# A change to a kernel

A Trainium2 kernel in raw Bass. Each change is traced through the code before it is run; then its result is given, and at the end why.

## The inputs

From the reference program:

~~~python
D_MODEL = 1024
BATCH = 1
SEQ = 512
DEPTH = 1
N_MOD = 6
EPS = 1e-6
GM_CHUNK = 128
GM_HEAD = 128
GM_GROUPS = D_MODEL // GM_HEAD
GM_WIDTH = GM_GROUPS * GM_HEAD
SSM_INNER = 2 * D_MODEL
SSM_HEAD_DIM = 64
SSM_HEADS = SSM_INNER // SSM_HEAD_DIM
SSM_GROUPS = 8
SSM_STATE = 128
SSM_CONV = 4
SSM_CHUNK = 128
CONV_DIM = SSM_INNER + 2 * SSM_GROUPS * SSM_STATE
D_FF = 4 * D_MODEL
IN_SIZES = (GM_WIDTH, GM_WIDTH, SSM_INNER, CONV_DIM, SSM_HEADS, D_MODEL, D_MODEL)
IN_WIDTH = sum(IN_SIZES)
CHUNK = 64
D_MIX = D_MODEL
D_POOL = D_MIX // 2
POOL_WINDOWS = (2, 4, 8, 16)
N_POOL_GROUPS = len(POOL_WINDOWS)
POOL_GROUP = D_POOL // N_POOL_GROUPS
D_RWKV = D_MIX - D_POOL
RWKV_HEAD = 64
N_RWKV_HEADS = D_RWKV // RWKV_HEAD
DECAY_LORA = 64
AAA_LORA = 64
D_SHIFT = 3 * D_RWKV + DECAY_LORA + AAA_LORA
D_IN = 2 * D_POOL + D_SHIFT + D_RWKV
NORM_EPS = 1e-6
GN_EPS = 64e-5
_drawn_inputs = setup_inputs
def setup_inputs(seed=0):
    out = dict(first_inputs(seed))
    for name, value in second_inputs(seed + 1).items():
        if name != "x":
            out[name + "_2"] = value
    return out
def setup_inputs(seed=0):
    import zlib
    import numpy as np
    out = dict(_drawn_inputs(seed))
    spreads = {}
    factors = {'b_mod': 2.683,
     'gm_norm_w': 8.0,
     'gm_bs': 3.859,
     'conv_b': 8.0,
     'd_skip': 5.315,
     'ssm_norm_w': 5.3,
     'pool_scale_2': 3.527,
     'a0_2': 3.133,
     'k_k_2': 6.323,
     'gn_gain_2': 3.035,
     'gn_bias_2': 7.32}
    for name, (base, spread) in spreads.items():
        noise = np.random.default_rng([zlib.crc32(name.encode()), seed]).standard_normal(out[name].shape)
        drawn = base * np.exp(spread * noise) if base else spread * noise
        out[name] = jnp.asarray(drawn.astype(out[name].dtype))
    for name, factor in factors.items():
        out[name] = (out[name] * factor).astype(out[name].dtype)
    return out
~~~

## The kernel

This version passes the check below. Parts that the changes do not touch are left out, as marked.

~~~python
from contextlib import ExitStack
import concourse.bass as bass
from concourse import mybir
F32 = mybir.dt.float32
F32R = mybir.dt.float32r
BF16 = mybir.dt.bfloat16
U8 = mybir.dt.uint8
ALU = mybir.AluOpType
ACTF = mybir.ActivationFunctionType
P = 128
EM05 = 0.6065306597126334
T = 512
NC = 4
D = 1024
KT = 8
NEG = -1.0e30
DONE = object()
# ... lines 18 to 25 left out
K7 = (0, 1, 2, 4, 5, 6, 3)
REST = 4
def build_program(nc, A, out, blocks):
# ... lines 29 to 31 left out
    def sem(name):
        return ctx.enter_context(nc.semaphore(name))
# ... lines 34 to 52 left out
    small = sb("small", [P, 64])
# ... lines 54 to 57 left out
    Hh = sb("Hh", [P, KT, T], F32R)
    Hl = sb("Hl", [P, KT, T], F32R)
    tmp = [sb(f"tmp{i}", [P, T]) for i in range(3)]
    acc = sb("acc", [P, T])
    rb = sb("rb", [P, T])
    EPS, GEPS, EPS2, warm = small[:, 0:1], small[:, 1:2], small[:, 2:3], small[:, 60:61]
# ... lines 64 to 81 left out
    sqb = region(82, *((f"sqb{i}", [P, T]) for i in range(8)))
    nrm = region(68, *((f"nrm{i}", [P, T]) for i in range(2)))
    wsT, wraw = region(74, ("wsT", [P, KT, P]), ("wraw", [P, KT, P]))
    GA, = region(82, ("GA", [P, KT, T]))
    GB, = region(32, ("GB", [P, KT, T]))
    R2h, R2l = region(48, ("R2h", [P, KT, T], F32R), ("R2l", [P, KT, T], F32R))
    YBh, YBl = region(0, ("YBh", [P, 16, T], F32R), ("YBl", [P, 16, T], F32R))
# ... lines 89 to 94 left out
    names2 = [("KR0", [P, 2, T]), ("KR1", [P, 2, T]), ("bt0", [P, T]), ("bt1", [P, T]),
              ("kt0", [P, T]), ("kt1", [P, T]), ("VT", [P, T]), ("Vn", [P, T]), ("Bn", [P, T]), ("Kn", [P, T]),
# ... lines 97 to 109 stand in the diff
    WSG, WA, WCS, WIP, WK = (Z[f"wk{i}"] for i in range(5))
    WKK, WR = acc, rb
# ... lines 112 to 114 left out
    PS = ctx.enter_context(nc.psum_tensor("PS", [P, 8, T], F32))
    BK = [PS[:, i, :] for i in range(8)]
# ... lines 117 to 119 left out
    def put(fill, tile, at, name, ap, n):
        fill.append((pr[tile][at:at + n, :], ap))
        where[name] = (tile, at)
        return at + n
    at = 0
    for name, ap, n in (("c", vec("c"), 8), ("b_mod", vec("b_mod"), 48), ("conv_b", vec("conv_b"), 32),
                        ("gm_norm_w", vec("gm_norm_w"), 8), ("ssm_norm_w", vec("ssm_norm_w"), 16),
                        ("final_norm_w", vec1("final_norm_w"), 8), ("norm_gain_2", vec("norm_gain_2"), 8)):
        at = put(fill1, 1, at, name, ap, n)
    put(fill2, 0, 0, "conv_w", A["conv_w"].rearrange("a k (n p) -> (a k n) p", p=P), 128)
    at = 0
    for name, ap, n in (("pool_scale_2", vec("pool_scale_2"), 4), ("shift_mu_2", vec("shift_mu_2"), 13),
# ... lines 132 to 136 left out
        at = put(fill2, 2, at, name, ap, n)
    rC = at
    def colr(name, m, n):
        tile, r0 = where[name]
        return (pcA, pcB, pcC)[tile][:, r0 + m:r0 + m + n]
    def col(name, m):
        return colr(name, m, 1)
# ... lines 144 to 193 left out
    s_dve, s_act, s_pool = sem("s_dve_own"), sem("s_act_own"), sem("s_pool_own")
    s_pt, s_pc = sem("s_par_turned"), sem("s_par_cols")
# ... lines 196 to 211 left out
    s_spread, s_nb, s_hfree = sem("s_spread"), sem("s_nb"), sem("s_h_free")
    s_relu, s_f2 = sem("s_relu"), sem("s_relu2")
# ... lines 214 to 221 stand in the diff
    s_id, s_gr, s_gc, s_avc, s_avd = (sem(n) for n in ("s_id", "s_gram", "s_gcopy", "s_av_act", "s_av_dve"))
# ... lines 223 to 225 left out
    s_gm, s_gmd, s_gs, s_gn = (sem(n) for n in ("s_gm", "s_gmd", "s_gs", "s_gn"))
    s_gt, s_pu, s_pg, s_pm, s_py = (sem(n) for n in ("s_gt", "s_pool_u", "s_pool_g", "s_pool_m", "s_pool_y"))
    s_xo, s_xg, s_o8 = sem("s_xo"), sem("s_xg"), sem("s_o8")
    s_ott, s_ot, s_od, s_out = sem("s_out_turned"), sem("s_ot_act"), sem("s_ot_dve"), sem("s_out")
    ring, freed_by = {}, [(s_xt0, 8)] * 3
    def turn(name, sm, value, bank=None):
        b = len(ring) % 3 if bank is None else bank
        ring[name] = (BK[b], *freed_by[b])
# ... lines 234 to 326 left out
    DT, AA, CU, NCU, EC, WE, EL, SC = (dts[:, i, :] for i in range(8))
# ... lines 328 to 396 left out
    def pool_program(pool):
# ... lines 398 to 420 left out
        own = 0
# ... lines 422 to 454 left out
            m2(pool.tensor_copy(Z["id64"][64 * i:64 * i + 64, :], ident[64 * i:64 * i + 64, 64 * i:64 * i + 64]))
# ... lines 456 to 467 left out
        mt = Z["mt"]
# ... lines 469 to 486 left out
        for m8, base, step, mult in ((M_LO, -1, -1, 1), (M_SU, -1, 1, -1), (M_U, 0, 1, -1)):
# ... lines 488 to 496 left out
    def pe_program(pe):
        side, main = [iter(())], [iter(())]
# ... lines 499 to 504 left out
        def gemm(name, xh, xl, base=None, at=(), order=None, free=False):
            bank, fs, fv = ring[name]
            pe.wait_ge(fs, fv)
            first, end = tile0[name], last_tile(name)
            for t in range(first, end):
                s = t % 3
                kt = tiles[t].shape[1]
                pe.wait_ge(s_whi, t + 1)
                pe.wait_ge(s_wlo, t + 1)
                for k in (order or range(kt)):
                    kk = (t - first) * KT + k
                    at_k = order.index(k) if order else kk
                    if base is not None:
                        pe.wait_ge(s_hi, base + at_k + 1)
                        pe.wait_ge(s_lo, base + at_k + 1)
                    pe.matmul(bank[:, :], whi[s][:, k, :], xh[:, kk, :], start=kk == 0, stop=False)
                    pe.matmul(bank[:, :], whi[s][:, k, :], xl[:, kk, :], start=False, stop=False)
                    last = pe.matmul(bank[:, :], wlo[s][:, k, :], xh[:, kk, :], start=False,
                                     stop=t == end - 1 and k == (order or range(kt))[-1])
                    if k == (order or range(kt))[-1]:
                        last.then_inc(s_tile, 1)
                    elif free:
                        last.then_inc(s_hfree, 1)
                    if k in at:
                        step()
            return bank
# ... lines 531 to 734 left out
        ALL = range(KT)
# ... lines 736 to 849 left out
        bd = Z["bd"]
# ... lines 851 to 853 left out
        def low_rank(f, q, name):
            bank, fs, fv = ring[(name, f)]
# ... lines 856 to 858 left out
        def head_sums(name, src):
            bank, fs, fv = ring[name]
            pe.wait_ge(fs, fv)
            pe.matmul(bank[:, :], bd[:, :], src[:, :], start=True, stop=True).then_inc(s_hs, 1)
        def pooled(m):
            bank, fs, fv = ring[("pm", m)]
            pe.wait_ge(fs, fv)
# ... lines 866 to 890 stand in the diff
        QUADS = [(par, h) for par in range(2) for h in range(2)]
        def rwkv(f):
            KR, bt, kt = Z[f"KR{f % 2}"], Z[f"bt{f % 2}"], Z[f"kt{f % 2}"]
            Vn, Bn, Kn, KA, QG = (Z[n] for n in ("Vn", "Bn", "Kn", "KA", "QG"))
            Ln, Xx, Tt, AU, RB, RK, Ww = (Z[n] for n in ("Ln", "Xx", "Tt", "AU", "RB", "RK", "Ww"))
            Pb, Sb, CS, Rp, I64, YT = (Z[n] for n in ("Pb", "Sb", "CS", "Rp", "id64", "YT"))
# ... lines 897 to 923 left out
            pe.wait_ge(s_shift, shiftn[("v2", f)])
            pe.wait_ge(s_gs, 2 * f)
# ... lines 926 to 997 left out
                                   start=False, stop=True)
# ... lines 999 to 1004 stand in the diff
                    pe.wait_ge(s_pe, 2 * f + 1)
# ... lines 1006 to 1019 left out
                if c == 3:
                    for j in range(4):
                        for par, h in QUADS:
# ... lines 1023 to 1028 stand in the diff
                j, par = divmod(c, 2)
                ms = pe.matmul(BK[5 + par][:, j * 64:(j + 1) * 64], Sb[:, c, :], Rp[:, c, :], start=False, stop=c >= 6,
                               skip_group_check=True)
            ms.then_inc(s_y, 1)
            yield
# ... lines 1034 to 1042 stand in the diff
        for f in range(4):
            main[0] = prep(f)
            for n, m in WINDOWS[f]:
                if (n, m) == ("k", 0):
# ... lines 1047 to 1057 stand in the diff
        t = tile0[("o8", 0)]
        s = t % 3
        pe.wait_ge(s_whi, t + 1)
        pe.wait_ge(s_wlo, t + 1)
        pe.wait_ge(s_hi, B_Y + 8)
        pe.wait_ge(s_lo, B_Y + 8)
        for m in range(6):
            bank, fs, fv = ring[("o8", m)]
            pe.wait_ge(fs, fv)
            pe.matmul(bank[:, :], whi[s][:, m, :], Hh[:, 7, :], start=True, stop=False)
            pe.matmul(bank[:, :], whi[s][:, m, :], Hl[:, 7, :], start=False, stop=False)
            last = pe.matmul(bank[:, :], wlo[s][:, m, :], Hh[:, 7, :], start=False, stop=True)
# ... lines 1070 to 1077 left out
        pe.wait_ge(s_gn, 4)
# ... lines 1079 to 1082 left out
        bank, fs, fv = ring[("sums", 3)]
# ... lines 1084 to 1094 left out
    def act_program(act):
        side, main = [iter(())], [iter(())]
# ... lines 1097 to 1192 left out
        def conv(q):
# ... lines 1194 to 1196 left out
            for k in range(KT):
# ... lines 1198 to 1202 left out
                if k == 1:
# ... lines 1204 to 1207 left out
                    act.activation(a[:, :], bank[:, :], ACTF.Identity, scale=cw(3, tile),
                                   bias=col("conv_b", tile)).then_inc(s_ca, 1)
# ... lines 1210 to 1224 left out
        def ssd(g):
            def decays(c, i):
# ... lines 1227 to 1233 left out
                for h in (2 * i, 2 * i + 1):
                    cc = c * 32 + g * 4 + h
                    e = act.activation(dec[n % 2][:, h * 128:(h + 1) * 128], BK[3][:, h * 128:(h + 1) * 128], ACTF.Exp,
                                       bias=NCU[:, cc:cc + 1])
# ... lines 1238 to 1265 left out
        main[0] = after([("z", 0), ("z", 1)], conv, gate_z)
# ... lines 1267 to 1366 left out
        act.wait_ge(s_pc, 3)
        act.activation(warm, EPS, ACTF.Sqrt).then_inc(s_act, 1)
        act.wait_ge(s_sums, 1)
        act.activation(small[:, 24:28], ring[("sums", 0)][0][:, 0:4], ACTF.Sqrt, bias=EPS,
                       scale=1.0 / D).then_inc(s_sqrt, 1)
        for m in range(KT):
# ... lines 1373 to 1375 left out
            act.activation(Hh[:, m, :], tmp[m % 3][:, :], ACTF.Identity, bias=modc[:, 24 + m:25 + m]).then_inc(s_hi, 1)
        for f in range(2):
            for m in range(16):
# ... lines 1379 to 1382 left out
                if i >= 3:
                    act.wait_ge(s_lo, B_FF + i - 2)
                else:
                    act.wait_ge(s_lo, B_H2 + 8)
# ... lines 1387 to 1390 left out
                act.activation(YBh[:, m, :], q[:, :], ACTF.Copy).then_inc(s_hi, 1)
            for m in range(KT):
                slot(("f2", 8 * f + m))
                if f == 1:
                    act.wait_ge(s_xt, 16 + m + 1)
                    for i, to in enumerate((acc, rb)):
                        scale = 1.0 if i == 0 else col("final_norm_w", m)
                        if m == 0:
                            b = to
                        else:
                            n = 2 * (m - 1) + i
                            b = tmp[n % 3]
                            act.wait_ge(s_acc, 6 + max(n - 2, 0)) if n >= 3 else act.wait_ge(s_lo, B_FF + 32)
                        act.activation(b[:, :], XT[:, m, :], ACTF.Square, scale=scale).then_inc(s_sq, 1)
        act.activation(warm, EPS, ACTF.Sqrt).then_inc(s_act, 1)
        act.wait_ge(s_x2, 1)
        act.activation(small[:, 28:32], small[:, 28:32], ACTF.Sqrt, bias=EPS2, scale=1.0 / D).then_inc(s_sqrt, 1)
# ... lines 1408 to 1413 stand in the diff
                act.wait_ge(s_tile, last_tile(("f2", 15)))
            act.activation(Hh[:, m, :], tmp[m % 3][:, :], ACTF.Copy).then_inc(s_hi, 1)
            if m == 1:
                act.wait_ge(s_spread, 3)
                act.activation(Z["YT"][:, :], ring[("spread", 2)][0][:, :], ACTF.Copy).then_inc(s_xr, 1)
        def pad_in(name):
            bank = bank_of(name)
            act.wait_ge(*pad_free(name))
# ... lines 1422 to 1446 stand in the diff
                if f > 0 and s == 0:
# ... lines 1448 to 1454 stand in the diff
                    act.activation(fx[:, 8:16], fx[:, 0:8], ACTF.Exp, scale=-L).then_inc(s_dx, 1)
                    act.wait_ge(s_cs, 3 * f + 2)
                    act.activation(fx[:, 16:24], c8(WCS[:, :])[:, :, 63], ACTF.Exp, scale=-L).then_inc(s_dx, 1)
                if s == late + 5:
                    act.activation(WIP[:, :], WCS[:, :], ACTF.Exp, scale=L).then_inc(s_dx, 1)
                if s == late + 6:
                    act.wait_ge(s_cs, 3 * f + 3)
# ... lines 1462 to 1470 stand in the diff
                if s == 16:
# ... lines 1472 to 1483 stand in the diff
            if i == 0:
                act.wait_ge(s_y, f)
            act.activation(dst, BK[7][:, :], ACTF.Copy).then_inc(s_nat, 1)
        def rwkv(f):
# ... lines 1488 to 1491 left out
            act.activation(c8(Z["Xx"][:, :]), Z["id64"][:, :].unsqueeze(1).to_broadcast([P, 8, 64]),
                           ACTF.Copy).then_inc(s_id, 1)
# ... lines 1494 to 1499 left out
            act.activation(KA[0:64, :, :, 1, :], BK[5][0:64, :].rearrange("p (j h v) -> p j h v", j=4, h=2),
                           ACTF.Copy).then_inc(s_avc, 1)
            act.wait_ge(s_nt, 4 * f + 2)
            act.activation(KA[:, :, :, 0, :], BK[7][:, :].rearrange("p (j h k) -> p j h k", j=4, h=2),
                           ACTF.Copy).then_inc(s_nat, 1)
            yield
# ... lines 1506 to 1513 stand in the diff
                act.activation(Z["Tt"][:, :].rearrange("p (a t) -> p a t", a=2), PS[:, 5:7, 0:256],
                               ACTF.Copy).then_inc(s_ww, 1)
# ... lines 1516 to 1521 left out
            act.activation(QG[0:64, :, :, :, :].rearrange("p h j a t -> p h (j a t)"), PS[0:64, 3:5, :],
                           ACTF.Copy).then_inc(s_qa, 1)
# ... lines 1524 to 1526 left out
            for h in range(2):
                hs = slice(64 * h, 64 * h + 64)
                e = act.activation(Pb[hs, :, hs].rearrange("p (j a) t -> p a j t", a=2), pair(3)[hs, :, :, :], ACTF.Copy)
# ... lines 1530 to 1535 stand in the diff
                    for h in range(2):
                        hs = slice(64 * h, 64 * h + 64)
                        e = act.activation(Sb[hs, 1:5, hs], CS[hs, 1:5, :], ACTF.Copy)
# ... lines 1539 to 1541 left out
            for h in range(2):
# ... lines 1543 to 1548 stand in the diff
                act.wait_ge(s_x2, 9)
# ... lines 1550 to 1559 stand in the diff
        for f in range(4):
            main[0] = prep(f)
            for n, m in WINDOWS[f]:
                tile_steps((n + "2", m), KT)
            drain()
# ... lines 1565 to 1576 stand in the diff
        y_hi(7)
        slot(("o8", 0))
        for m in range(KT):
            act.wait_ge(s_xo, 6 + m + 1)
            if m == 0:
                act.activation(acc[:, :], XT[:, 0, :], ACTF.Square).then_inc(s_sq, 1)
            else:
                if m >= 4:
                    act.wait_ge(s_acc, 18 + m - 3)
                act.activation(tmp[m % 3][:, :], XT[:, m, :], ACTF.Square).then_inc(s_sq, 1)
            act.wait_ge(s_sq, 24 + m + 1)
            act.activation(XT[:, m, :], XT[:, m, :], ACTF.Copy, scale=col("final_gain_2", m)).then_inc(s_xg, 1)
        act.activation(warm, EPS, ACTF.Sqrt).then_inc(s_act, 1)
        act.wait_ge(s_sums, 4)
        act.activation(small[:, 24:28], ring[("sums", 3)][0][:, 0:4], ACTF.Sqrt, bias=EPS,
                       scale=1.0 / D).then_inc(s_sqrt, 1)
        act.wait_ge(s_rstd, 5)
        for c in range(NC):
            act.wait_ge(s_ott, c + 1)
            act.activation(OT[:, c, 0:512], BK[3 + c][:, :], ACTF.Copy, scale=small[:, 24 + c:25 + c]).then_inc(s_ot, 1)
    def dve_program(v):
        side, main = [iter(())], [iter(())]
        nown = 0
        def own(ins):
            nonlocal nown
            ins.then_inc(s_dve, 1)
            nown += 1
# ... lines 1604 to 1626 left out
        def split_lo(dst, src, hi):
            return v.tensor_tensor(dst, src, hi.bitcast(F32), ALU.subtract)
# ... lines 1629 to 1852 left out
        def tile_steps(name, n, at=4):
# ... lines 1854 to 1863 left out
        main[0] = after([("z", 0), ("z", 1)], conv, gate_z)
# ... lines 1865 to 1972 left out
        def norm_splits(n, scale, bias):
            bank = ring[("spread", n)][0]
            v.wait_ge(s_spread, n + 1)
            for m in range(KT + 1):
# ... lines 1977 to 1982 left out
                if m > 0:
                    j = m - 1
                    v.wait_ge(s_hi, (B_H2, B_H3)[n] + j + 1)
                    if bias is None:
                        split_lo(Hl[:, j, :], tmp[j % 3][:, :], Hh[:, j, :]).then_inc(s_lo, 1)
                    else:
                        v.scalar_tensor_tensor(out=Hl[:, j, :], in0=tmp[j % 3][:, :], scalar=bias(j),
                                               in1=Hh[:, j, :].bitcast(F32), op0=ALU.add,
                                               op1=ALU.subtract).then_inc(s_lo, 1)
        v.wait_ge(s_sqrt, 1)
        v.reciprocal(small[:, 24:28], small[:, 24:28]).then_inc(s_rstd, 1)
        v.wait_ge(s_xt, 8)
        norm_splits(0, lambda m: opc[:, 8 + m:9 + m], lambda m: modc[:, 24 + m:25 + m])
        for f in range(2):
            for m in range(16):
# ... lines 1998 to 2002 left out
                v.wait_ge(s_hi, B_FF + i + 1)
                split_lo(YBl[:, m, :], q[:, :], YBh[:, m, :]).then_inc(s_lo, 1)
            for m in range(KT):
                slot(("f2", 8 * f + m))
                bank = bank_of(("f2", 8 * f + m))
                v.scalar_tensor_tensor(out=XT[:, m, :], in0=bank[:, :], scalar=modc[:, 40 + m:41 + m], in1=XT[:, m, :],
                                       op0=ALU.mult, op1=ALU.add).then_inc(s_xt, 1)
                if f == 1 and 0 < m < 7:
                    for i, to in enumerate((acc, rb)):
                        n = 2 * (m - 1) + i
                        add_square(to, tmp[n % 3], 8 + 2 * m + i + 1, 6 + n + 1)
        sc4 = lambda i: small[:, 24 + 4 * i:28 + 4 * i]
        own(v.tensor_tensor(opc[:, 0:8], colr("final_norm_w", 0, 8), colr("norm_gain_2", 0, 8), ALU.mult))
        v.wait_ge(s_dve, nown)
        v.wait_ge(s_sums, 2)
        v.tensor_copy(sc4(1), ring[("sums", 1)][0][:, 0:4]).then_inc(s_rstd, 1)
        v.wait_ge(s_rstd, 2)
        v.wait_ge(s_sums, 3)
        v.scalar_tensor_tensor(out=sc4(1), in0=sc4(1), scalar=1e-6, in1=ring[("sums", 2)][0][:, 0:4], op0=ALU.mult,
                               op1=ALU.add).then_inc(s_x2, 1)
        v.wait_ge(s_sqrt, 2)
        v.reciprocal(sc4(1), sc4(1)).then_inc(s_rstd, 1)
        v.wait_ge(s_sqrt, 3)
        v.reciprocal(sc4(0), sc4(0)).then_inc(s_rstd, 1)
        v.wait_ge(s_xt, 24)
        norm_splits(1, lambda m: opc[:, m:m + 1], None)
        def x_scaled(m):
# ... lines 2030 to 2036 stand in the diff
            v.wait_ge(s_pad, padn[name])
            if shiftn[name] > 1:
                v.wait_ge(s_shift, shiftn[name] - 1)
            own(v.tensor_tensor(d[:, :], b[:, 15:T + 15], b[:, 16:], ALU.subtract))
            v.wait_ge(s_dve, nown)
            v.scalar_tensor_tensor(out=dst[:, :], in0=d[:, :], scalar=col("shift_mu_2", tile), in1=b[:, 16:],
                                   op0=ALU.mult, op1=ALU.add).then_inc(s_shift, 1)
        def prep(f):
# ... lines 2045 to 2051 stand in the diff
                if s == late + 2:
# ... lines 2053 to 2058 stand in the diff
                    v.tensor_copy(fx[:, 0:8], fy[:, :, 31]).then_inc(s_cs, 1)
                    v.wait_ge(s_cs, 3 * f + 1)
                    v.tensor_tensor(fy, fy, fx[:, 0:8].unsqueeze(2).to_broadcast([P, 8, 64]), ALU.subtract).then_inc(s_cs, 1)
                if s == late + 4:
                    v.wait_ge(s_cs, 3 * f + 2)
                    v.tensor_tensor(WSG[:, :], WCS[:, :], WSG[:, :], ALU.subtract).then_inc(s_cs, 1)
# ... lines 2065 to 2143 stand in the diff
        def rwkv(f):
# ... lines 2145 to 2150 stand in the diff
            v.wait_ge(s_id, f + 1)
            v.wait_ge(s_m2, N_MSK)
            v.wait_ge(s_y, f)
            own(masked(Xx, MX[0], grams[:, :, :, 0, :]))
# ... lines 2155 to 2173 stand in the diff
                yield
            v.wait_ge(s_q, f + 1)
# ... lines 2176 to 2180 left out
            v.tensor_tensor(CS[:, 1:9, :].rearrange("p (j a) t -> p a j t", a=2), pair(5),
                            fx[:, 24:32].rearrange("p (j a) -> p a j", a=2).unsqueeze(3).to_broadcast([P, 2, 4, 64]),
# ... lines 2183 to 2188 stand in the diff
                v.scalar_tensor_tensor(out=CS[:, c + 1, :], in0=BK[7][:, 0:64], scalar=fx[:, 24 + c:25 + c],
                                       in1=CS[:, c + 1, :], op0=ALU.mult, op1=ALU.add).then_inc(s_sc, 1)
                if c == 2:
                    v.wait_ge(s_p, 3 * f + 3)
                    v.tensor_tensor(Z["Rp"][:, :, :].rearrange("p (j a) t -> p a j t", a=2), pair(3),
# ... lines 2194 to 2218 stand in the diff
        def pool_sum(m, i):
            b, *others = pool_pads(m)
            src = b if i == 0 else others[(i - 1) % 2]
            n = 1 << i
            if i == 0:
                v.wait_ge(s_pad, padn[("ua2", m)])
                v.wait_ge(s_shift, shiftn[("v2", min(m + 1, 3))])
            else:
                v.wait_ge(s_dve, nown)
            own(v.tensor_tensor(others[i % 2][:, 16:], src[:, 16:], src[:, 16 - n:T + 16 - n], ALU.add))
        def pool_mean(m):
            b, *others = pool_pads(m)
            src, n, q = others[m % 2], 2 << m, WKK
            v.wait_ge(s_dve, nown)
# ... lines 2233 to 2236 left out
            v.wait_ge(s_dve, nown)
            own(v.tensor_tensor(q[:, 0:n - 1], src[:, 16:16 + n - 1], Z["rc"][:, 0:n - 1], ALU.mult))
            v.wait_ge(s_dve, nown)
            v.tensor_tensor(q[:, 0:n - 1], q[:, 0:n - 1], b[:, 16:16 + n - 1], ALU.subtract).then_inc(s_pu, 1)
        def pool_y(m):
# ... lines 2242 to 2248 stand in the diff
            for n, m in WINDOWS[f]:
                tile_steps((n + "2", m), KT)
# ... lines 2251 to 2262 stand in the diff
            v.wait_ge(s_x2, m + 2)
            v.tensor_tensor(XT[:, m, :], XT[:, m, :], bank[:, :], ALU.add).then_inc(s_xo, 1)
        drain()
        y_lo(7, 7)
        slot(("o8", 0))
        for m in range(KT):
            if m < 6:
# ... lines 2270 to 2273 left out
                bank = ring[("o8", m)][0]
# ... lines 2275 to 2277 left out
            v.tensor_tensor(XT[:, m, :], XT[:, m, :], bank[:, :], ALU.add).then_inc(s_xo, 1)
# ... lines 2279 to 2281 left out
        v.reciprocal(small[:, 24:28], small[:, 24:28]).then_inc(s_rstd, 1)
# ... lines 2283 to 2318 left out
~~~

## The check

Each version is built for the chip and then run in the instruction-level simulator with its race detector on. The run must end, and the outputs must be finite and agree with the reference within bounds. A version can fail by a data race, a semaphore race, a deadlock, NaN or inf, wrong values, a read of memory that it has not written, or a refusal by the build. The simulator fills memory that was never written with NaN and refuses most reads of bytes that still belong to an earlier tile. The race detector takes semaphore waits and drains, with what follows from them, as order. Queue order serves between TensorE's matmuls and transposes, except in the row-tile case below; on another engine it does not order a compute instruction's write after an earlier compute instruction's read, whatever the distance. It also counts as data races, when nothing orders them, two engines on one PSUM bank and 32-partition quadrant, reads included; two matmuls from different row tiles of one tiling mode into one bank and quadrant; and two Pool instructions in which different Q7 cores both read or both write the same 16 partitions, the cores being counted from each operand's start partition. A wait on an engine's compute instruction covers its earlier compute instructions. Most reads of SBUF or PSUM bytes last written under another tensor's name are refused, padding included.

## Change 1, to the kernel above

~~~diff
--- before.py
+++ after.py
@@ -97,13 +97,13 @@
               ("KA", [P, 4, 2, 2, 64]), ("QG", [P, 2, 4, 2, 64]), ("Rp", [P, 8, 64])]
     names2 += [(n, [P, T]) for n in ("Xx", "Tt", "Ww")]
     names2 += [(f"wk{i}", [P, T]) for i in range(5)]
-    names2 += [("Y", [P, KT, T]), ("YT", [P, T]), ("GT", [P, T]), ("BO0", [P, T]), ("BO1", [P, T])]
+    names2 += [("Y", [P, KT, T]), ("YT", [P, T]), ("GQ", [P, T]), ("BO0", [P, T]), ("BO1", [P, T])]
     names2 += [("LR", [P, T]), ("WU", [P, T]), ("PW", [P, T])]
     names2 += [("Pb", [P, 8, P]), ("Sb", [P, 8, P]), ("CS", [P, 9, 64])]
     names2 += [(n, [P, T]) for n in ("Ln", "AU", "RB", "RK")]
     names2 += [(f"pad{i}", [P, T + 16]) for i in range(3)]
     names2 += [("bd", [P, P]), ("fx0", [P, 32]), ("fx1", [P, 32]),
-               ("rc", [P, 16]), ("omka", [P, 4]), ("mt", [P, P]), ("id64", [P, 64]), ("rs", [P, T])]
+               ("rc", [P, 16]), ("omka", [P, 4]), ("kah", [P, 4]), ("hwa", [P, 8]), ("mt", [P, P]), ("id64", [P, 64]), ("rs", [P, T])]
     names2 += [(f"msk{i}", [P, 64], U8) for i in range(9)]
     Z = {n[0]: t for n, t in zip(names2, region(0, *names2))}
     Y = Z["Y"]
@@ -214,8 +214,9 @@
     s_hi, s_lo = sem("s_split_hi"), sem("s_split_lo")
     B_YA, B_B2, B_B1, B_MX, B_H2, B_FF, B_H3, B_Y = 8, 16, 24, 32, 40, 48, 80, 88
     s_m2, s_xr, s_x2 = sem("s_masks"), sem("s_x_row"), sem("s_x2")
-    s_pad, s_shift, s_lr = sem("s_pad"), sem("s_shift"), s_act
+    s_pad, s_shift, s_lr = sem("s_pad"), sem("s_shift"), sem("s_lr_tanh")
     s_dw, s_sgm, s_cs, s_dx, s_ip = sem("s_dw"), sem("s_sigm"), sem("s_cs"), sem("s_decay_exp"), sem("s_fx")
+    s_half = sem("s_half_cols")
     s_kk, s_kq, s_hs, s_ks, s_keys = sem("s_kk"), sem("s_kq"), sem("s_hsum"), sem("s_ksqrt"), sem("s_keys")
     s_rec, s_bo = sem("s_rec"), sem("s_bonus")
     s_nt, s_nat = sem("s_nt"), sem("s_nat")
@@ -866,25 +867,25 @@
             pe.wait_ge(s_pu, m + 1)
             pe.matmul(bank[:, :], Z["PW"][:, m * 128:(m + 1) * 128], WKK[:, :], start=True, stop=True).then_inc(s_pm, 1)
         def prep(f):
-            late = 10 if f == 0 else 0
+            late, apart = (10, 2) if f == 0 else (0, 4)
             for s in range(8 * len(WINDOWS[f])):
                 if s == late:
                     if f == 0:
                         pe.wait_ge(s_par2, N_W2)
-                        pe.wait_ge(s_lr, 3)
+                        pe.wait_ge(s_lr, 1)
                     low_rank(f, 0, "dw")
-                if s == late + 2:
+                if s == late + apart:
                     low_rank(f, 64, "da")
-                if s == (13 if f else 18):
+                if s == (15 if f else 14):
                     pe.wait_ge(s_kq, f + 1)
                     pe.wait_ge(s_m2, N_BD)
                     head_sums(("hk", f), tmp[1])
-                if s == (31 if f else 39):
+                if s == (33 if f else 37):
                     pe.wait_ge(s_rec, f + 1)
                     head_sums(("hv", f), WR)
                 if s == 8 and f > 1:
                     pooled(f - 2)
-                if s == 50:
+                if f == 3 and s == 44:
                     pooled(2)
                 yield
         HALF = [slice(0, 64), slice(64, 128)]
@@ -999,6 +1000,8 @@
             ms.then_inc(s_p, 1)
             yield
             yield
+            if f in (1, 2):
+                yield
             for c in range(1, 7):
                 if c == 1:
                     pe.wait_ge(s_pv, f + 1)
@@ -1023,6 +1026,7 @@
                             pe.matmul(BK[5 + par][HALF[h], j * 64:(j + 1) * 64], QG[HALF[par], h, j, 1, :],
                                       mat(RB, par, h, j), start=False, stop=False, skip_group_check=True)
                 yield
+            yield
             pe.wait_ge(s_sb, 2 * f + 2)
             pe.wait_ge(s_pe, 2 * f + 2)
             for c in range(1, 8):
@@ -1034,9 +1038,10 @@
             pe.wait_ge(s_yc, f + 1)
             pe.matmul(BK[7][:, :], bd[:, :], YT[:, :], start=True, stop=True).then_inc(s_gm, 1)
             yield
+            yield
             pe.wait_ge(s_gs, 2 * f + 1)
             pe.wait_ge(s_gmd, f + 1)
-            pe.matmul(BK[7][:, :], bd[:, :], Ww[:, :], start=True, stop=True).then_inc(s_gm, 1)
+            pe.matmul(BK[7][:, :], bd[:, :], Z["GQ"][:, :], start=True, stop=True).then_inc(s_gm, 1)
             yield
             yield
         gemm_two((("lr", 0), ("k2", 0)), Hh, Hl, B_H3)
@@ -1047,11 +1052,14 @@
                     for _ in ALL:
                         step()
                 else:
-                    gemm((n + "2", m), Hh, Hl, None, ALL)
+                    gemm((n + "2", m), Hh, Hl, None, ALL, free=(n, m) == ("ga", 3))
             drain()
             side[0] = rwkv(f)
         step()
-        pooled(3)
+        def last_pooled():
+            yield
+            pooled(3)
+        main[0] = last_pooled()
         for m in range(6):
             gemm(("o7", m), Hh, Hl, B_Y, ALL, K7)
         drain()
@@ -1408,6 +1416,7 @@
         act.wait_ge(s_sums, 2)
         act.activation(small[:, 24:28], ring[("sums", 1)][0][:, 0:4], ACTF.Sqrt, bias=EPS,
                        scale=1.0 / D).then_inc(s_sqrt, 1)
+        act.activation(small[:, 61:62], EPS, ACTF.Tanh)
         for m in range(KT):
             act.wait_ge(s_nb, 8 + m + 1)
             if m == 0:
@@ -1422,25 +1431,29 @@
             act.activation(pad_of(name)[:, 16:], bank[:, :], ACTF.Copy).then_inc(s_pad, 1)
         def gate_a(m):
             bank = bank_of(("ga2", m))
-            act.wait_ge(s_py, m)
-            act.activation(tmp[2][:, :], bank[:, :], ACTF.Silu).then_inc(s_pg, 1)
+            act.activation(Y[:, m, :], bank[:, :], ACTF.Silu).then_inc(s_pg, 1)
         def gate_b(m):
             bank = bank_of(("gb2", m))
-            act.wait_ge(s_gn, m)
-            act.activation(Z["GT"][:, :], bank[:, :], ACTF.Silu).then_inc(s_gt, 1)
+            act.activation(Y[:, 4 + m, :], bank[:, :], ACTF.Silu).then_inc(s_gt, 1)
         L = EM05
+        def y_hi(m):
+            act.wait_ge(s_py, m + 1) if m < 4 else act.wait_ge(s_gn, m - 3)
+            if m not in (3, 6, 7):
+                act.wait_ge(s_hfree, 7 + m + 1)
+            act.activation(Hh[:, m, :], Y[:, m, :], ACTF.Copy).then_inc(s_hi, 1)
         def low_rank(f, i):
             act.wait_ge(s_dw, 2 * f + i + 1)
             act.wait_ge(s_rec, f)
-            act.wait_ge(s_pc, 6)
-            act.activation((WSG, WA)[i][:, :], ring[(("dw", "da")[i], f)][0][:, :], ACTF.Sigmoid,
-                           bias=col(("w0_2", "a0_2")[i], f)).then_inc(s_sgm, 1)
+            act.wait_ge(s_half, 1)
+            act.activation((WSG, WA)[i][:, :], ring[(("dw", "da")[i], f)][0][:, :], ACTF.Tanh,
+                           bias=Z["hwa"][:, 4 * i + f:4 * i + f + 1], scale=0.5).then_inc(s_sgm, 1)
         def prep(f):
             fx = Z[f"fx{f % 2}"]
             late = 4 if f == 0 else 0
             for s in range(8 * len(WINDOWS[f])):
                 if f == 0 and s == 0:
                     pad_in(("lr", 0))
+                    pad_in(("k2", 0))
                 if f == 0 and s == 2:
                     act.wait_ge(s_shift, 1)
                     act.activation(Z["LR"][0:64, :], Z["LR"][0:64, :], ACTF.Tanh).then_inc(s_lr, 1)
@@ -1448,7 +1461,7 @@
                     pad_in(("ua2", f - 1))
                 if s == late + 1:
                     low_rank(f, 0)
-                if s == late + 3:
+                if s == (7 if f == 0 else 5):
                     low_rank(f, 1)
                 if s == late + 4:
                     act.wait_ge(s_cs, 3 * f + 1)
@@ -1462,9 +1475,9 @@
                     act.wait_ge(s_dx, 5 * f + 3)
                     act.activation(WCS[:, :], WCS[:, :], ACTF.Exp, scale=-L).then_inc(s_dx, 1)
                     act.activation(WSG[:, :], WSG[:, :], ACTF.Exp, scale=-L).then_inc(s_dx, 1)
-                if s == (8 if f else 3):
+                if s == 8 and f > 0:
                     pad_in(("k2", f))
-                if s == 12:
+                if s == (13 if f else 6):
                     act.wait_ge(s_kk, f + 1)
                     act.wait_ge(s_keys, f)
                     act.activation(tmp[1][:, :], WKK[:, :], ACTF.Square).then_inc(s_kq, 1)
@@ -1472,12 +1485,16 @@
                     pad_in(("r2", f))
                 if s == 24:
                     pad_in(("v2", f))
-                if f > 0 and s == 32:
+                if f > 0 and s == 38:
                     gate_a(f - 1)
-                if s == (32 if f == 0 else 46):
+                if s == (32 if f == 0 else 41):
                     gate_b(f)
                 if f == 3 and s == 48:
                     pad_in(("ua2", 3))
+                if f == 3 and s >= 49:
+                    at = {49: 0, 50: 1, 51: 2, 53: 3, 54: 4, 55: 5}.get(s)
+                    if at is not None:
+                        y_hi(K7[at])
                 yield
         def natural(f, i, dst):
             act.wait_ge(s_nt, 4 * f + i + 1)
@@ -1506,8 +1523,6 @@
             for q in range(1, 6):
                 n = 5 * f + q
                 act.wait_ge(s_lw, 2 * n - 1)
-                if q == 1:
-                    act.wait_ge(s_gn, f)
                 act.activation(Z["Ww"][:, :].rearrange("p (a t) -> p a t", a=2), PS[:, 3:5, 0:256],
                                ACTF.Copy).then_inc(s_ww, 1)
                 act.wait_ge(s_lw, 2 * n)
@@ -1530,6 +1545,8 @@
             e.then_inc(s_pv, 1)
             yield
             yield
+            if f in (1, 2):
+                yield
             for c in range(1, 7):
                 if c == 4:
                     act.wait_ge(s_sc, 6 * f + 3)
@@ -1543,6 +1560,7 @@
                 hs = slice(64 * h, 64 * h + 64)
                 e = act.activation(Sb[hs, 5:8, hs], CS[hs, 5:8, :], ACTF.Copy)
             e.then_inc(s_sb, 1)
+            yield
             act.wait_ge(s_y, f + 1)
             act.wait_ge(s_gn, f)
             if f == 0:
@@ -1550,10 +1568,13 @@
             act.activation(Z["YT"][:, :].rearrange("p (j a t) -> p a j t", j=4, a=2), pair(5), ACTF.Copy).then_inc(s_yc, 1)
             yield
             act.wait_ge(s_gmd, f + 1)
-            act.activation(Z["Ww"][:, :], Z["YT"][:, :], ACTF.Square).then_inc(s_gs, 1)
-            yield
+            act.activation(Z["GQ"][:, :], Z["YT"][:, :], ACTF.Square).then_inc(s_gs, 1)
+            yield
+            yield
+            for i in range(4 if f == 0 else 0):
+                yield
             act.wait_ge(s_gm, 2 * f + 2)
-            act.activation(Z["Ww"][:, :], BK[7][:, :], ACTF.Sqrt, bias=GEPS, scale=1.0 / 64).then_inc(s_gs, 1)
+            act.activation(Z["GQ"][:, :], BK[7][:, :], ACTF.Sqrt, bias=GEPS, scale=1.0 / 64).then_inc(s_gs, 1)
             yield
             yield
         slot(("lr", 0))
@@ -1565,12 +1586,9 @@
             side[0] = rwkv(f)
         gate_a(3)
         step()
-        def y_hi(m):
-            act.wait_ge(s_py, m + 1) if m < 4 else act.wait_ge(s_gn, m - 3)
-            act.activation(Hh[:, m, :], Y[:, m, :], ACTF.Copy).then_inc(s_hi, 1)
         act.wait_ge(s_tile, last_tile(("ga2", 3)))
-        for m in K7:
-            y_hi(m)
+        y_hi(6)
+        y_hi(3)
         for m in range(6):
             tile_steps(("o7", m), 7)
         drain()
@@ -2030,7 +2048,10 @@
             v.wait_ge(s_xr, 1)
             v.scalar_tensor_tensor(out=XT[:, m, :], in0=XT[:, m, :], scalar=col("final_norm_w", m), in1=Z["YT"][:, :],
                                    op0=ALU.mult, op1=ALU.mult).then_inc(s_x2, 1)
-        own(v.tensor_scalar(Z["omka"][:, :], colr("k_a_2", 0, 4), -1.0, 1.0, ALU.mult, ALU.add))
+        own(v.tensor_scalar(Z["omka"][:, :], colr("k_a_2", 0, 4), -0.5, 1.0, ALU.mult, ALU.add))
+        own(v.tensor_scalar(Z["kah"][:, :], colr("k_a_2", 0, 4), 0.5, None, ALU.mult))
+        own(v.tensor_scalar(Z["hwa"][:, 0:4], colr("w0_2", 0, 4), 0.5, None, ALU.mult))
+        v.tensor_scalar(Z["hwa"][:, 4:8], colr("a0_2", 0, 4), 0.5, None, ALU.mult).then_inc(s_half, 1)
         v.wait_ge(s_m2, N_C0)
         def shift(name, tile, dst):
             b, d = pad_of(name), tmp[0]
@@ -2045,7 +2066,7 @@
             fx, fy = Z[f"fx{f % 2}"], c8(WCS[:, :])
             KR, bt, kt = Z[f"KR{f % 2}"], Z[f"bt{f % 2}"], Z[f"kt{f % 2}"]
             q = tmp[1]
-            late = 4 if f == 0 else 0
+            late, o = (4, 0) if f == 0 else (0, 2)
             for s in range(8 * len(WINDOWS[f])):
                 if f == 0 and s == 0:
                     shift(("lr", 0), 12, Z["LR"])
@@ -2053,6 +2074,8 @@
                     v.wait_ge(s_sgm, 2 * f + 1)
                     if f == 0:
                         v.wait_ge(s_m2, N_C0)
+                    own(v.tensor_scalar(WSG[:, :], WSG[:, :], 0.5, 0.5, ALU.mult, ALU.add))
+                    v.wait_ge(s_dve, nown)
                     own(v.tensor_tensor_scan(WCS[:, :], Z["rs"][:, :], WSG[:, :], 0.0, ALU.mult, ALU.add))
                 if s == late + 3:
                     v.wait_ge(s_dve, nown)
@@ -2065,79 +2088,83 @@
                 if s == late + 8:
                     v.wait_ge(s_dx, 5 * f + 2)
                     v.tensor_tensor(fx[:, 24:31], fx[:, 16:23], fx[:, 9:16], ALU.mult).then_inc(s_ip, 1)
-                if s == 10:
+                if s == (10 if f else 1):
                     shift(("k2", f), 4 + f, WK)
-                if s == 11:
+                if s == (11 if f else 2):
                     v.wait_ge(s_shift, shiftn[("k2", f)])
                     if f >= 2:
                         v.wait_ge(s_pm, f - 1)
                     v.tensor_scalar(WKK[:, :], WK[:, :], col("k_k_2", f), None, ALU.mult).then_inc(s_kk, 1)
-                if s == 14:
+                if s == (16 if f else 10):
                     v.wait_ge(s_hs, 2 * f + 1)
-                    v.tensor_scalar(q[:, :], ring[("hk", f)][0][:, :], 1e-24, None, ALU.max).then_inc(s_ks, 1)
+                    v.tensor_scalar(q[:, :], ring[("hk", f)][0][:, :], 1e-24, 2.0, ALU.max, ALU.mult).then_inc(s_ks, 1)
                     v.wait_ge(s_ks, f + 1)
-                if 15 <= s < 19:
-                    qs = slice((s - 15) * 128, (s - 14) * 128)
+                at = 17 if f else 11
+                if at <= s < at + 4:
+                    qs = slice((s - at) * 128, (s - at + 1) * 128)
                     own(v.reciprocal(q[:, qs], q[:, qs]))
-                if s == 19:
+                if s == 19 + o:
                     v.wait_ge(s_dx, 5 * f + 5)
                     own(v.scalar_tensor_tensor(out=KR[:, 0, :], in0=WKK[:, :], scalar=-1.0, in1=WSG[:, :],
                                                op0=ALU.mult, op1=ALU.mult))
-                if s == 20:
+                if s == 20 + o:
                     v.wait_ge(s_sgm, 2 * f + 2)
                     v.wait_ge(s_dve, nown)
-                    own(v.tensor_tensor(WKK[:, :], WKK[:, :], WA[:, :], ALU.mult))
-                if s == 21:
+                    own(v.scalar_tensor_tensor(out=WKK[:, :], in0=WA[:, :], scalar=1.0, in1=WKK[:, :], op0=ALU.add,
+                                               op1=ALU.mult))
+                if s == 21 + o:
                     v.wait_ge(s_dve, nown)
                     own(v.tensor_tensor(WKK[:, :], WKK[:, :], q[:, :], ALU.mult))
-                if s == 22:
+                if s == 22 + o:
                     v.wait_ge(s_dve, nown)
                     own(v.tensor_tensor(bt[:, :], WKK[:, :], WIP[:, :], ALU.mult))
-                if s == 23:
+                if s == 23 + o:
                     v.wait_ge(s_dve, nown)
-                    own(v.tensor_scalar(q[:, :], WA[:, :], col("k_a_2", f), Z["omka"][:, f:f + 1], ALU.mult, ALU.add))
-                if s == 24:
+                    own(v.tensor_scalar(q[:, :], WA[:, :], Z["kah"][:, f:f + 1], Z["omka"][:, f:f + 1], ALU.mult, ALU.add))
+                if s == 24 + o:
                     v.wait_ge(s_dve, nown)
                     own(v.tensor_tensor(WK[:, :], WK[:, :], q[:, :], ALU.mult))
-                if s == 25:
+                if s == 25 + o:
                     v.wait_ge(s_dve, nown)
                     v.tensor_tensor(kt[:, :], WK[:, :], WIP[:, :], ALU.mult).then_inc(s_keys, 1)
-                if s == 26:
+                if s == 26 + o:
                     shift(("r2", f), f, WR)
-                if s == 28:
+                if s == 28 + o:
                     v.wait_ge(s_shift, shiftn[("r2", f)])
                     v.wait_ge(s_keys, f + 1)
                     own(v.tensor_tensor(KR[:, 1, :], WR[:, :], WCS[:, :], ALU.mult))
-                if s == 29:
+                if s == 29 + o:
                     v.wait_ge(s_dve, nown)
                     v.scalar_tensor_tensor(out=WR[:, :], in0=WR[:, :], scalar=col("r_k_2", f), in1=WK[:, :],
                                            op0=ALU.mult, op1=ALU.mult).then_inc(s_rec, 1)
-                if s == 30:
+                if s == 30 + o:
                     if f > 0:
                         v.wait_ge(s_nt, 4 * f - 3)
                     shift(("v2", f), 8 + f, Z["VT"])
-                if s == (33 if f else 39):
+                if s == (35 if f else 39):
                     v.wait_ge(s_hs, 2 * f + 2)
                     v.wait_ge(s_shift, shiftn[("v2", f)])
                     v.tensor_tensor(Z[f"BO{f % 2}"][:, :], Z["VT"][:, :], ring[("hv", f)][0][:, :],
                                     ALU.mult).then_inc(s_bo, 1)
-                if f == 0 and 34 <= s < 38:
-                    x_scaled(s - 34)
-                if f == 1 and s in (0, 1, 5, 6):
-                    x_scaled(4 + (0, 1, 5, 6).index(s))
+                if f == 1 and s in (5, 6, 7, 8, 9, 12, 13, 14):
+                    x_scaled((5, 6, 7, 8, 9, 12, 13, 14).index(s))
                 if f > 0:
-                    if 34 <= s < 34 + f:
-                        pool_sum(f - 1, s - 34)
-                    if s == 39:
+                    if 36 <= s < 36 + f:
+                        pool_sum(f - 1, s - 36)
+                    if s == 41:
                         pool_mean(f - 1)
                 if s == 12 and f > 1:
                     pool_y(f - 2)
-                if s == 53:
+                if f == 3 and s == 46:
                     pool_y(2)
                 if f == 3 and s >= 49 and s < 53:
                     pool_sum(3, s - 49)
                 if f == 3 and s == 54:
                     pool_mean(3)
+                if f == 3 and s >= 50:
+                    at = {50: 0, 51: 1, 52: 2, 54: 3, 55: 4}.get(s)
+                    if at is not None:
+                        y_lo(K7[at], at)
                 yield
         def masked(dst, mask, src):
             return v.copy_predicated(two(dst[:, :]), mask[:, :].unsqueeze(1).unsqueeze(1).to_broadcast([P, 2, 4, 64]), src)
@@ -2145,6 +2172,7 @@
             fx, KR, KA, QG, CS = Z[f"fx{f % 2}"], Z[f"KR{f % 2}"], Z["KA"], Z["QG"], Z["CS"]
             Xx, YT = Z["Xx"], Z["YT"]
             grams = PS[:, 3:5, :].rearrange("p h (j a t) -> p h j a t", j=4, a=2)
+            tail = norm_end(f - 1) if f in (1, 2) else iter(())
             for i in range(REST if f == 0 else 0):
                 yield
             v.wait_ge(s_gr, 4 * f + 1)
@@ -2155,19 +2183,25 @@
             masked(Z["RB"], M_U, grams[:, :, :, 1, :]).then_inc(s_gc, 1)
             v.wait_ge(s_gr, 4 * f + 2)
             masked(Z["Ln"], M_LO, pair(5)).then_inc(s_gc, 1)
-            for i in range(3):
-                yield
+            yield
+            next(tail, DONE)
+            yield
+            next(tail, DONE)
+            yield
             v.wait_ge(s_gr, 4 * f + 3)
             own(masked(Z["AU"], M_SU, grams[:, :, :, 0, :]))
             masked(Z["RK"], M_U, grams[:, :, :, 1, :]).then_inc(s_gc, 1)
-            for i in range(2):
-                yield
+            yield
+            next(tail, DONE)
+            yield
             v.wait_ge(s_gr, 4 * f + 4)
             v.tensor_copy(KA[64:128, :, :, 1, :], BK[6][64:128, :].rearrange("p (j h v) -> p j h v", j=4,
                                                                              h=2)).then_inc(s_avd, 1)
             yield
             for q in range(1, 6):
-                yield
+                next(tail, DONE)
+                yield
+                next(tail, DONE)
                 yield
                 v.wait_ge(s_lx, 5 * f + q)
                 masked(Xx, MX[q], pair(3)).then_inc(s_xx, 1)
@@ -2183,6 +2217,8 @@
                             ALU.mult).then_inc(s_pe, 1)
             yield
             yield
+            if f in (1, 2):
+                yield
             for c in range(1, 7):
                 v.wait_ge(s_s, 6 * f + c)
                 v.wait_ge(s_pe, 2 * f + 1)
@@ -2194,25 +2230,39 @@
                                     KR[:, 1, :].rearrange("p (j a t) -> p a j t", j=4, a=2), ALU.add).then_inc(s_pe, 1)
                 yield
             yield
+            yield
             v.wait_ge(s_gm, 2 * f + 1)
             v.wait_ge(s_yc, f + 1)
             v.scalar_tensor_tensor(out=YT[:, :], in0=BK[7][:, :], scalar=-1.0 / 64, in1=YT[:, :], op0=ALU.mult,
                                    op1=ALU.add).then_inc(s_gmd, 1)
             yield
             yield
-            q = Z["Ww"]
+            if f == 2:
+                yield
+                for _ in norm_end(f):
+                    yield
+            if f == 3:
+                for _ in norm_end(f):
+                    pass
+        def norm_end(f):
+            q, YT = Z["GQ"], Z["YT"]
             v.wait_ge(s_gs, 2 * f + 2)
-            own(v.reciprocal(q[:, :], q[:, :]))
+            for i in range(4):
+                qs = slice(i * 128, (i + 1) * 128)
+                own(v.reciprocal(q[:, qs], q[:, qs]))
+                yield
             v.wait_ge(s_dve, nown)
             own(v.scalar_tensor_tensor(out=YT[:, :], in0=YT[:, :], scalar=col("gn_gain_2", f), in1=q[:, :],
                                        op0=ALU.mult, op1=ALU.mult))
+            yield
             v.wait_ge(s_dve, nown)
             v.wait_ge(s_bo, f + 1)
             own(v.scalar_tensor_tensor(out=YT[:, :], in0=YT[:, :], scalar=col("gn_bias_2", f), in1=Z[f"BO{f % 2}"][:, :],
                                        op0=ALU.add, op1=ALU.add))
+            yield
             v.wait_ge(s_dve, nown)
             v.wait_ge(s_gt, f + 1)
-            v.tensor_tensor(Y[:, 4 + f, :], YT[:, :], Z["GT"][:, :], ALU.mult).then_inc(s_gn, 1)
+            v.tensor_tensor(Y[:, 4 + f, :], YT[:, :], Y[:, 4 + f, :], ALU.mult).then_inc(s_gn, 1)
             yield
         def pool_pads(m):
             return (Z["pad2"], Z["pad0"], Z["pad1"])
@@ -2242,7 +2292,10 @@
             v.wait_ge(s_pm, m + 1)
             v.wait_ge(s_pg, m + 1)
             v.scalar_tensor_tensor(out=Y[:, m, :], in0=ring[("pm", m)][0][:, :], scalar=col("pool_scale_2", m),
-                                   in1=tmp[2][:, :], op0=ALU.mult, op1=ALU.mult).then_inc(s_py, 1)
+                                   in1=Y[:, m, :], op0=ALU.mult, op1=ALU.mult).then_inc(s_py, 1)
+        def y_lo(m, at):
+            v.wait_ge(s_hi, B_Y + at + 1)
+            split_lo(Hl[:, m, :], Y[:, m, :], Hh[:, m, :]).then_inc(s_lo, 1)
         slot(("lr", 0))
         for f in range(4):
             main[0] = prep(f)
@@ -2251,12 +2304,9 @@
             drain()
             side[0] = rwkv(f)
         step()
+        y_lo(6, 5)
         pool_y(3)
-        def y_lo(m, at):
-            v.wait_ge(s_hi, B_Y + at + 1)
-            split_lo(Hl[:, m, :], Y[:, m, :], Hh[:, m, :]).then_inc(s_lo, 1)
-        for at, m in enumerate(K7):
-            y_lo(m, at)
+        y_lo(3, 6)
         for m in range(6):
             tile_steps(("o7", m), 7)
             bank = bank_of(("o7", m))
~~~

### Trace

**1. Hunks in order.**
- Names: `GT` becomes `GQ`; `kah` (16 B) and `hwa` (32 B) join the region at base 0.
- Semaphores: `s_lr` gets its own; `s_half` is new.
- PE `prep`: `da`, `hk`, `hv` and `pooled(2)` move. PE `rwkv`: extra yields, and the second head-sum reads `GQ`. `ga,3` gets `free=True`. `pooled(3)` moves inside the `o7` gemm.
- ACT: a Tanh warm-up into `small[:,61:62]`. Gates write `Y` in place. `y_hi` moves up with an `s_hfree` wait. Sigmoid becomes Tanh with `hwa`. `prep` slots move and call `y_hi`. `rwkv` uses `GQ`, and one `s_gn` wait goes. After the loop, `y_hi(6)` and `y_hi(3)` remain.
- DVE: `omka`, `kah`, `hwa`; affine on `WSG`; factor 2 before the reciprocal; shifted slots; `x_scaled` entirely at f=1; `norm_end` split off; `y_lo` partly in `prep`.

**2. Is the tanh algebra right?** sigmoid(x) = 0.5 + 0.5·tanh(x/2). `scale=0.5` with a bias of half of `w0_2`/`a0_2` gives tanh(x/2). `WSG` is restored by `0.5, 0.5, ALU.mult, ALU.add`. `WA` stays t, so `WKK` becomes kk·(1+t), and `1e-24, 2.0, ALU.max, ALU.mult` followed by the reciprocal gives 1/(2n²). The product is kk·a/n², as before. The key factor 1 − ka/2 + t·ka/2 equals 1 − ka + a·ka. Values match.

**3. Who writes `hwa` before ACT reads it?** DVE writes columns 0:4, then 4:8 with `.then_inc(s_half, 1)`. ACT waits `s_half, 1`, and a wait on a compute instruction covers its engine's earlier compute instructions. `kah` is read at s = 23+o after `v.wait_ge(s_dve, nown)`. The code that fills the parameter columns is left out.

**4. `s_lr`.** Before, the value 3 on `s_act` was two warm-ups plus the tanh. Now only the LR tanh increments `s_lr`, and PE waits for 1. The count agrees. `small[:,61:62]` has no printed reader.

**5. Early k2 work at f=0.** ACT does both `pad_in` calls at s=0. DVE shifts k2 at s=1 and writes `WKK` at s=2. ACT squares at s=6 after `s_kk`, and PE sums at s=14 after `s_kq`. `tmp[1]` was last read in `norm_splits`, which precedes the `s_kk` increment on DVE. Nothing printed forms a cycle.

**6. Does `x_scaled` still finish before `YT` is overwritten?** It now runs at f=1, s = 5..14. ACT in `rwkv(0)` keeps `act.wait_ge(s_x2, 9)`, which is 1 + 8 increments. DVE's own wait on `s_yc` is more than 20 side steps in (4 for REST, 3, 2, 1, at least 10 for the q loop), past main step 14. Both the race and the deadlock are excluded.

**7. `norm_end` and `GQ`.** It yields 7 times (4, 1, 1, 1), and `rwkv(f+1)` supplies 3 + 10 = 13 `next` calls, so it finishes. The next `YT` write waits `s_gn, f`, and the later `GQ` square follows it on ACT. The removed `s_gn` wait protected `Ww` as the norm buffer; `Ww` no longer holds it. PE reads `GQ` after `s_gs` 2f+1, and ACT overwrites it after `s_gm` 2f+2.

**8. Gates in `Y`.** `gate_b(m)` writes `Y[:, 4+m]`, which `norm_end` multiplies after `s_gt`. `gate_a(m)` writes `Y[:, m]`, which `pool_y` multiplies after `s_pg`. Each slot is written once per producer, so the dropped single-buffer waits are not needed.

**9. `pooled(2)` at 44.** `pool_mean(2)` is at DVE f=3, s=41, and `pool_y(2)` at 46 waits `s_pm` 3. `pool_mean(3)` at 54 therefore overwrites `WKK` after PE's read.

**10. Which `y_hi` calls does ACT make?** The table is `{49: 0, 50: 1, 51: 2, 53: 3, 54: 4, 55: 5}` and the call is `y_hi(K7[at])` with `K7 = (0, 1, 2, 4, 5, 6, 3)`:
- s=49: m=0, `s_hi` becomes B_Y+1 = 89
- s=50: m=1, 90
- s=51: m=2, 91
- s=53: m=4, 92
- s=54: m=5, 93
- s=55: K7[5] = 6, so m=6, 94

Does s=55 exist? The loop length is 8·len(WINDOWS[3]), and the old code already needed s=54, so there are at least 56 steps. It exists. After the loop ACT runs `y_hi(6)` again (95), then `y_hi(3)` (96). `y_hi(6)` is executed twice.

**11. Does DVE show the same pattern?** Its table is `{50: 0, 51: 1, 52: 2, 54: 3, 55: 4}`, giving m = 0, 1, 2, 4, 5, then `y_lo(6, 5)` and `y_lo(3, 6)` once each. That is seven calls, against ACT's eight.

**12. Is the first `y_hi(6)` ordered after PE's reads of `Hh[:, 6]` in `ga2,3`?** The guard `if m not in (3, 6, 7): act.wait_ge(s_hfree, 7 + m + 1)` skips m=6. The preceding call, m=5, waits for 13, which covers k=5 and not k=6. `act.wait_ge(s_tile, last_tile(("ga2", 3)))` comes only after the loop. The only wait in this call is `s_gn, 3`, which is DVE work. ACT's write can therefore meet PE's k=6 matmuls; part of ACT's `tile_steps` is unseen.

**13. Is the second `y_hi(6)` ordered after readers of the first?** `y_lo(6, 5)` waits `s_hi` ≥ 94, met by the first write, then reads `Hh[:, 6]`. ACT's second write waits only for `s_gn` 3 and the `ga2,3` tile, neither of which follows that DVE read. PE in `o7,0` reads `Hh[:, 6]` at at_k=5, also after 94, and races the same write. These do not depend on hidden lines.

**14. Later effects.** `s_hi` 95 now arrives before `y_hi(3)`. PE's read of `Hh[:, 3]` at at_k=6 and DVE's `y_lo(3, 6)` both wait for 95, so each can run beside that write and take the old contents. `o8` waits B_Y+8 = 96, met by `y_hi(3)` before `y_hi(7)` writes `Hh[:, 7]`. PE also waits `s_lo`, but `y_lo(7, 7)` itself waits for 96, so it has the same gap.

**15. Could a deadlock come first?** `y_hi(6)` at s=55 needs `norm_end(2)` to have run in both side streams. Printed DVE yields for `rwkv(2)` come to roughly 45, below 56. The ACT stream's length is partly left out, so this remains only possible.

**16. Weighing.** The duplicated `y_hi(6)` leaves unordered accesses to `Hh[:, 6]`, and shifted `s_hi` counts leave more on `Hh[:, 3]` and `Hh[:, 7]`. Wrong values could follow, but the race detector should meet the unordered accesses first. The forecast is a data race.

Verdict before the run: it fails with a data race (chance of passing: 3 in 100).

### Result

The version failed with a data race.

~~~text
RaceCondition: Single-core race (core 0)
WRITE(Hh) without proper synchronization with prior op READ(Hh) which is PE instruction #7207, but this WRITE is only synchronized with PE instructions through #7204.
Prior Instruction I-11183 :  PE Matmult out=[dt.float32@PS_set:[[4096, 128], [1, 512]]] in=[dt.float32r@Hh_set+3072:[[4096, 128], [1, 512]], dt.float32r@wlo0_set+768:[[1024, 128], [1, 128]]] start_tensor_calc=False stop_tensor_calc=False tile_size=(128, 128) tile_position=(0, 0)  update:S[s_h_free]++1
Current Instruction I-14107 : ACT Activation wait:S[s_gn]>=3 out=[dt.float32r@Hh_set+3072:[[4096, 128], [1, 512]]] in=[dt.float32@Y_set+3072:[[4096, 128], [1, 512]], 0, 1, 0] func=ActivationFunctionType.Copy  update:S[s_split_hi]++1
~~~

## Trying a fix

Steps 10 and 12 found it: `55: 5` makes the extra `y_hi(6)`, I-14107, whose `s_gn` wait leaves it synchronized only through #7204, before PE's #7207 (I-11183) reads `Hh[:, 6]`. Dropping the entry keeps the later `y_hi(6)`, behind the `s_tile` wait its guard expects.

~~~diff
--- before.py
+++ after.py
@@ -1493,5 +1493,5 @@
                     pad_in(("ua2", 3))
                 if f == 3 and s >= 49:
-                    at = {49: 0, 50: 1, 51: 2, 53: 3, 54: 4, 55: 5}.get(s)
+                    at = {49: 0, 50: 1, 51: 2, 53: 3, 54: 4}.get(s)
                     if at is not None:
                         y_hi(K7[at])
~~~

ACT then splits m = 0, 1, 2, 4, 5 in `prep` and 6, 3, 7 after it, so `s_hi` reaches 94, 95 and 96 with the matching writes, as DVE and PE expect. The remaining `y_hi(6)` follows the `ga2,3` tile and the drained `rwkv(2)`, which also removes the possible deadlock of step 15. The risk left is a second fault behind the first, in the moved slots or left-out lines. Chance of passing: 92 in 100.

The patched version passed the check.

The run confirms that without `55: 5` no race is reported and no deadlock occurs; the patched version was not run on a chip. The patch cures the fault and adds no wait. It gives up only the split of `Hh[:, 6]` inside `prep(3)`. The printed code shows another place: keep step 55, take 6 out of the guard so that the call waits for `s_hfree` 14, and drop the later `y_hi(6)`; that was not run.

## Why change 1 failed

The check requires a write to be ordered after an earlier read on another engine. Before the change every `y_hi` call stood behind `act.wait_ge(s_tile, last_tile(("ga2", 3)))`, which covers all reads by that gemm. The Trainium skill's architecture page says that engines run in parallel and synchronize only through semaphores, and calls unsynced access to the same memory a real hazard. On a chip, `ga2,3` could therefore be computed from overwritten data.

The trace in hindsight. The forecast of a data race was right, and step 12 decided it. That step left part of ACT's `tile_steps` open; the message settles that no hidden wait covered the read. Step 7 is too general: the 13 `next` calls of `rwkv(f+1)` serve only `norm_end(0)` and `norm_end(1)`, while `rwkv(2)` and `rwkv(3)` run their own `norm_end` to its end. That did not touch the verdict.

Step 15's deadlock doubt about step 55 is not settled by the patched version. Its last early call, `y_hi(5)`, waits for `s_gn` 2 and `s_hfree` 13, and its `y_hi(6)`, which waits for `s_gn` 3, comes after the loop. The first run reported the write of `I-14107`, the `y_hi(6)` of step 55, so that call had passed its wait for `s_gn` 3 and did not deadlock there; the race report stopped the run.

The further races of steps 13 and 14, from the repeated `y_hi(6)` and its early `s_hi` counts, were not reported. The patched version lacks their source: five calls in `prep`, then `y_hi(6)` and `y_hi(3)`, bring `s_hi` to 95, and `y_hi(7)` brings it to 96.

To carry over. When writes into a reused operand buffer are moved ahead of the wait that closed its last reader, list every moved call by index. Check that each is ordered after that slice's final read, by its own wait or by an earlier one that still holds for it, and that the call does not also remain at its old place.
